# A change to a kernel

A Trainium2 kernel in raw Bass for eight cores. Each change is traced through the code before it is run; then its result is given, and at the end why.

## The inputs

From the reference program:

~~~python
D_MODEL = 1024
BATCH = 4
SEQ = 4096
DEPTH = 1
CHUNK = 64
SSM_INNER = 1024
SSM_HEAD_DIM = 64
SSM_HEADS = SSM_INNER // SSM_HEAD_DIM
SSM_GROUPS = 2
SSM_STATE = 128
SSM_CONV = 4
SSM_CONV_DIM = SSM_INNER + 2 * SSM_GROUPS * SSM_STATE
LRU_WIDTH = 1024
LRU_BLOCKS = 16
LRU_BLOCK = LRU_WIDTH // LRU_BLOCKS
LRU_CONV = 4
LRU_C = 8.0
FFN_DIM = 3072
FFN_CONV = 3
N_BRANCHES = 2
RMS_EPS = 1e-6
IN_SPLITS = (
    SSM_INNER,
    SSM_INNER + SSM_CONV_DIM,
    SSM_INNER + SSM_CONV_DIM + SSM_HEADS,
    SSM_INNER + SSM_CONV_DIM + SSM_HEADS + LRU_WIDTH,
    SSM_INNER + SSM_CONV_DIM + SSM_HEADS + 2 * LRU_WIDTH,
)
N_IN = SSM_INNER + SSM_CONV_DIM + SSM_HEADS + 2 * LRU_WIDTH + N_BRANCHES * D_MODEL
def setup_inputs(seed: int = 0) -> dict:
    key = jax.random.key(seed)
    ks = jax.random.split(key, 32)
    L = DEPTH
    f32 = jnp.float32
    def nrm(k, shape, scale):
        return jax.random.normal(k, shape, f32) * scale
    def gain(k, shape):
        return 1.0 + 0.05 * jax.random.normal(k, shape, f32)
    dt0 = jnp.exp(jax.random.uniform(ks[8], (L, SSM_HEADS), f32, np.log(1e-3), np.log(1e-1)))
    a_c = jax.random.uniform(ks[16], (L, LRU_WIDTH), f32, 0.9, 0.999)
    a0 = a_c ** (1.0 / LRU_C)
    return {
        "x": nrm(ks[0], (BATCH, SEQ, D_MODEL), 1.0),
        "mix_pre_norm": gain(ks[1], (L, D_MODEL)),
        "mix_post_norm": gain(ks[2], (L, D_MODEL)),
        "w_in": nrm(ks[3], (L, D_MODEL, N_IN), D_MODEL ** -0.5),
        "ssm_conv_w": nrm(ks[4], (L, SSM_CONV, SSM_CONV_DIM), SSM_CONV ** -0.5),
        "ssm_conv_b": nrm(ks[5], (L, SSM_CONV_DIM), 0.02),
        "ssm_dt_bias": dt0 + jnp.log(-jnp.expm1(-dt0)),
        "ssm_a_log": jnp.log(jax.random.uniform(ks[6], (L, SSM_HEADS), f32, 1.0, 16.0)),
        "ssm_d": 1.0 + 0.1 * jax.random.normal(ks[7], (L, SSM_HEADS), f32),
        "ssm_norm": gain(ks[9], (L, SSM_INNER)),
        "w_proj_ssm": nrm(ks[10], (L, SSM_INNER, D_MODEL), SSM_INNER ** -0.5),
        "lru_conv_w": nrm(ks[11], (L, LRU_CONV, LRU_WIDTH), LRU_CONV ** -0.5),
        "lru_conv_b": nrm(ks[12], (L, LRU_WIDTH), 0.02),
        "lru_wr": nrm(ks[13], (L, LRU_BLOCKS, LRU_BLOCK, LRU_BLOCK), LRU_BLOCK ** -0.5),
        "lru_br": nrm(ks[14], (L, LRU_BLOCKS, LRU_BLOCK), 0.02),
        "lru_wi": nrm(ks[15], (L, LRU_BLOCKS, LRU_BLOCK, LRU_BLOCK), LRU_BLOCK ** -0.5),
        "lru_bi": nrm(ks[17], (L, LRU_BLOCKS, LRU_BLOCK), 0.02),
        "lru_lambda": jnp.log(a0) - jnp.log1p(-a0),
        "w_proj_lru": nrm(ks[18], (L, LRU_WIDTH, D_MODEL), LRU_WIDTH ** -0.5),
        "gate_b": nrm(ks[19], (L, N_BRANCHES, D_MODEL), 0.02),
        "w_out": nrm(ks[20], (L, D_MODEL, D_MODEL), D_MODEL ** -0.5),
        "ffn_pre_norm": gain(ks[21], (L, D_MODEL)),
        "ffn_post_norm": gain(ks[22], (L, D_MODEL)),
        "w_ffn_up": nrm(ks[23], (L, D_MODEL, 2 * FFN_DIM), D_MODEL ** -0.5),
        "ffn_conv_w": nrm(ks[24], (L, FFN_CONV, 2 * FFN_DIM), FFN_CONV ** -0.5),
        "ffn_conv_b": nrm(ks[25], (L, 2 * FFN_DIM), 0.02),
        "w_ffn_down": nrm(ks[26], (L, FFN_DIM, D_MODEL), FFN_DIM ** -0.5),
    }
~~~

## The kernel

This version passes the check below. Parts that the changes do not touch are left out, as marked.

~~~python
import contextlib
import numpy as np
import ml_dtypes
import concourse.bass as bass
import concourse.mybir as mybir
from concourse.bass_utils import run_bass_kernel_spmd
F32 = mybir.dt.float32
BF16 = mybir.dt.bfloat16
AF = mybir.ActivationFunctionType
ALU = mybir.AluOpType
D = 1024
NIN = 6672
FF = 3072
T = 512
NJ = T // 128
EPS = 1e-6
# ... lines 17 to 23 stand in the diff
XB_LAST = 6
# ... lines 25 to 48 left out
        self.at = {}
        self.known = None
    def up(self, sem, *event, by=1):
        self.n[sem] = self.n.get(sem, 0) + by
        self.at[event] = (sem, self.n[sem])
        return self.sems.get(sem), by
    def same(self, event, as_event):
        self.at[event] = self.at[as_event]
    def on(self, *event):
        if self.known is None:
            return None, 0
        sem, value = self.known[event]
        return self.sems[sem], value
# ... lines 62 to 68 left out
        self.do = engine
        self.past = {}
    def wait_ge(self, sem, value):
        if sem is None or self.past.get(id(sem), 0) >= value:
            return
        self.past[id(sem)] = value
        self.do.wait_ge(sem, value)
SEMS = ["p_norm", "p_in", "p_ssd", "p_lru", "p_mix", "p_ffn",
# ... lines 77 to 82 left out
def build_program():
    nc = bass.Bass("TRN2", target_bir_lowering=False)
    NT = len(MODES)
    NF = MODES.count("F")
    F0 = MODES.index("F")
# ... lines 88 to 93 left out
    dram["w_up"] = nc.dram_tensor("w_up", [D, 2 * FF], F32, kind="ExternalInput").ap()
    dram["w_down"] = nc.dram_tensor("w_down", [FF, D], F32, kind="ExternalInput").ap()
# ... lines 96 to 102 stand in the diff
    wscr = nc.dram_tensor("wscr", [len(GROUPS), 128, 8 * 512], BF16).ap()
    es = contextlib.ExitStack()
    def sb(name, shape, dtype):
# ... lines 106 to 112 stand in the diff
    flag = sb("flag", [128, 1], F32)
    cst = sb("cst", [128, NCST], F32)
    U = tri[:, 0, :]
    G = tri[:, 1, :]
# ... lines 117 to 121 left out
    halo_l = sb("halo_l", [128, 8, 3], F32)
# ... lines 123 to 129 stand in the diff
    h_tok = [sb(f"h_tok{i}", [128, 1024], BF16) for i in range(2)]
# ... lines 131 to 135 left out
    xsT = [regA[:, 4096 + c * T:4096 + (c + 1) * T] for c in range(8)]
# ... lines 137 to 142 left out
    BT = [sb(f"BT{g}", [128, T], BF16) for g in range(2)]
    CT = [sb(f"CT{g}", [128, T], BF16) for g in range(2)]
    B_tok = [sb(f"B_tok{j}", [128, 256], BF16) for j in range(NJ)]
    y_aT = sb("y_aT", [128, 8, T], BF16)
# ... lines 147 to 157 stand in the diff
    xs_dec = sb("xs_dec", [128, 1024], BF16)
    ya_tok = sb("ya_tok", [128, 1024], BF16)
    xsD = sb("xsD", [128, 1024], BF16)
# ... lines 161 to 163 left out
    bank = [pair[i // 2][:, i % 2, :] for i in range(8)]
    bankb = [b.bitcast(BF16) for b in bank]
    resident = {g: slots[g[1]] if g[0] == "xb" else slots[3] if g[1] == 0 else y_aT for g in RESIDENT}
    tally = Tally()
    up, on = tally.up, tally.on
    where = {}
# ... lines 170 to 176 left out
    def hT_of(ti):
        return y_bT if ti in (0, 2) else hT
# ... lines 179 to 203 left out
    def full_chunks(ti):
        return [j for j in range(NJ) if full(ti, j)]
# ... lines 206 to 223 left out
    def pe_program(pe):
        frees = {}
        def take(b, at, *freed):
            for event in frees.get(b, ()):
                pe.wait_ge(*on(*event))
            frees[b] = freed
            where[at] = b
            return bank[b]
        def weights(ti, *g):
            k = len(plan)
            plan.append((ti, g))
            pe.wait_ge(*on("w_in", k))
            return k, slots[k % NSLOT]
# ... lines 237 to 244 left out
        def norm_T(n, ti, j, b):
# ... lines 246 to 252 stand in the diff
            pe.wait_ge(*on("nm_c", 1, ti, NJ - 1))
            pe.wait_ge(*on("wdt"))
            for j in range(NJ):
                for kc in range(8):
                    mm = pe.do.matmul(bank[b][:, j * 16:(j + 1) * 16], hT_of(ti)[:, kc, j * 128:(j + 1) * 128], wdt[:, kc, :],
                                      start=(kc == 0), stop=(kc == 7))
            mm.then_inc(*up("p_norm", "dt", ti))
# ... lines 260 to 266 stand in the diff
                    pe.do.matmul(bank[b][:, 64 + j * 16:80 + j * 16], G, adt[:, j, :], start=True, stop=not later)
                    for i in later:
                        pe.do.matmul(bank[b][:, 64 + j * 16:80 + j * 16], ONES, adt[:, i, :], start=False, stop=(i == later[-1]))
# ... lines 270 to 275 stand in the diff
                b = 2 * (i % 4) + u % 2
# ... lines 277 to 281 left out
            mm.then_inc(*up("p_in", "xb", ti, u0))
        def lx_pair(ti, p, w, pr):
            for ch in (2 * p, 2 * p + 1):
                b = 2 * pr + ch % 2
                take(b, ("lx", ti, ch), ("lx_free", ti, 2 * p))
# ... lines 287 to 293 stand in the diff
            pe.wait_ge(*on("xcb", ti, ch))
            pe.do.matmul(bank[2 * pr], bd[:, ch, :], xcb[ch % 2][:], start=True, stop=True)
            pe.do.matmul(bank[2 * pr + 1], bd[:, 8 + ch, :], xcb[ch % 2][:], start=True, stop=True).then_inc(*up("p_lru", "ri", ti, ch))
        def ly_pair(ti, p, w, pr):
            cs = last_cols(ti)
            for ch in (2 * p, 2 * p + 1):
# ... lines 300 to 323 stand in the diff
            b = 4 + ssd_k[0] % 4
# ... lines 325 to 327 left out
        def front(ti, j):
            js = slice(j * 128, (j + 1) * 128)
            b = ssd_bank(("cb", ti, j), ("cb_m", ti, j))
            for g in range(2):
                mm = pe.do.matmul(bank[b][:, g * 128:(g + 1) * 128], BT[g][:, js], CT[g][:, js], start=True, stop=True)
# ... lines 333 to 341 stand in the diff
            for g in range(2):
                b = ssd_bank(("st", ti, s, g), ("st_a", ti, s, g))
                for j in js:
                    pe.wait_ge(*on("xs_dec", ti, j))
                    rhs = xs_dec if full(ti, j) else xs_tok[j]
                    mm = pe.do.matmul(bank[b], B_tok[j][:, g * 128:(g + 1) * 128], rhs[:, g * 512:(g + 1) * 512],
                                      start=(j == js[0]), stop=(j == js[-1]))
                mm.then_inc(*up("p_ssd", "st", ti, s, g))
        def y_off(ti, j):
            js = slice(j * 128, (j + 1) * 128)
            pe.wait_ge(*on(*state_before(ti, j)))
            for g in range(2):
                b = ssd_bank(("yo", ti, j, g), ("yo_m", ti, j, g))
                pe.do.matmul(bank[b], CT[g][:, js], ssm_state_bf[:, g * 512:(g + 1) * 512],
                             start=True, stop=True).then_inc(*up("p_ssd", "yo", ti, j, g))
        def y_diag(ti, j):
            pe.wait_ge(*on("xdt", ti, j))
# ... lines 359 to 365 stand in the diff
                                      start=False, stop=(e8 == 7))
                mm.then_inc(*up("p_ssd", "yd", ti, j, g))
        def y_T(ti, j):
# ... lines 369 to 375 stand in the diff
            n = cs.stop - cs.start
            for k in range(2):
                take(2 * pr + k, ("mg", ti, m, k), ("mg_t", ti, m))
                mm = fm(bank[2 * pr + k][:, 0:n], w, 256 * k + (m % 2) * 128, hT_of(ti), cs)
            mm.then_inc(*up("p_mix", "mg", ti, m))
        def projections(ti, m, w, pr):
            cs = last_cols(ti)
            n = cs.stop - cs.start
            for k, y_T_ in ((0, y_aT), (1, y_bT)):
                take(2 * pr + k, ("mp", ti, m, k), ("mp_m", ti, m))
                mm = fm(bank[2 * pr + k][:, 0:n], w, 256 * k + (m % 2) * 128, y_T_, cs)
            mm.then_inc(*up("p_mix", "mp", ti, m))
        def w_out(ti):
            k0, w0 = weights(ti, "wo", 0)
# ... lines 390 to 399 left out
        def prefix_tile(ti, mode):
# ... lines 401 to 403 left out
            lx_pair(ti, 1, kept("lx", 0), 3)
# ... lines 405 to 412 stand in the diff
                        ly_pair(ti, p, w, p % 2)
# ... lines 414 to 423 left out
            if mode == "S":
# ... lines 425 to 429 left out
                norm_T(1, ti + 1, 3, 5)
# ... lines 431 to 436 stand in the diff
            y_off(ti, 3)
# ... lines 438 to 440 left out
            for m in range(9):
                if m < 8:
                    if m % 2 == 0:
                        gk, gw = weights(ti, "mg", m // 2)
# ... lines 445 to 447 left out
                if m > 0:
                    if m % 2 == 1:
                        pk, pw = weights(ti, "mp", m // 2)
# ... lines 451 to 458 left out
            for c in range(24):
                if c % 4 == 0:
                    gk, gw = weights(ti, "ug", c // 4)
# ... lines 462 to 474 left out
        def own_tile(ti):
            for h in (2, 0, 1):
                k, w = weights(ti, "xb", h)
                for i, (u0, u1) in enumerate(XB_PAIRS):
# ... lines 479 to 534 stand in the diff
                norm_T(2, ti, j, 2 * j)
            pe.wait_ge(*on("nm_c", 2, ti, NJ - 1))
            for c in range(24):
                if c % 4 == 0:
                    gk, gw = weights(ti, "ug", c // 4)
# ... lines 540 to 573 left out
        for ti, mode in enumerate(MODES):
# ... lines 575 to 578 left out
    def act_program(act):
        def ACT(out, in_, func, **kw):
            return act.do.activation(out=out, in_=in_, func=func, **kw)
# ... lines 582 to 635 left out
        def xb_out(ti, i):
            u0, u1 = XB_PAIRS[i]
            if MODES[ti] == "S" and u0 == 10:
                tally.same(("xb_fn", ti, u1), ("xb_free", ti, u0))
                return
            for u in (u0, u1):
                act.wait_ge(*on("xb_tap", ti, u, 2))
                dst = xsT[u] if u < 8 else BT[u - 8][:] if u < 10 else CT[u - 10][:]
                ACT(dst, xb_acc(u), AF.Silu).then_inc(*up("a_in", "xb_fn", ti, u))
# ... lines 645 to 694 left out
        def ly_out(ti, p):
            cs = last_cols(ti)
            for ch in (2 * p, 2 * p + 1):
                act.wait_ge(*on("ly", ti, ch))
                ACT(y_bT[:, ch, cs], bank[where["ly", ti, ch]][:, 0:cs.stop - cs.start], AF.Gelu_apprx_tanh).then_inc(*up("a_in", "ly_g", ti, ch))
        def gates_out(ti, m):
# ... lines 701 to 714 left out
            mm.then_inc(*up("a_mix", "mg_t", ti, m))
# ... lines 716 to 725 stand in the diff
            if full(ti, js[-1]):
                act.wait_ge(*on("yo", ti, js[-1], 1))
            ACT(ssm_state_bf[:], ssm_state[:], AF.Copy).then_inc(*up("a_ssd", "st_b", ti, s))
# ... lines 729 to 738 left out
        def y_T_out(ti, j):
            act.wait_ge(*on("yT", ti, j))
            if MODES[ti] == "H":
                act.wait_ge(*on("cv", GID["lx", 1]))
            ACT(y_aT[:, :, j * 128:(j + 1) * 128], bankb[where["yT", ti, j]].rearrange("p (c t) -> p c t", t=128),
                AF.Copy).then_inc(*up("a_ssd", "yT_c", ti, j))
# ... lines 745 to 813 left out
        def own_tile(ti):
            i_f = ti - F0
            if i_f == 0:
                act.wait_ge(*on("flagged"))
                ACT(ssm_state_bf[:], ssm_state[:], AF.Copy).then_inc(*up("a_ssd", "st_flag"))
            for i in range(6):
# ... lines 820 to 857 stand in the diff
                    wo_r(ti, j)
# ... lines 859 to 863 left out
            for c in range(25):
                if c < 24:
# ... lines 866 to 871 stand in the diff
                    for k in range(2):
# ... lines 873 to 880 stand in the diff
                    ACT(a, a, AF.Gelu_apprx_tanh).then_inc(*up("a_ffn", "ff_g", ti, c - 1))
            act.wait_ge(*on("edge_v", ti))
            ACT(edge_t[:, 0, :, 0, :], edge_t[:, 0, :, 0, :], AF.Gelu_apprx_tanh).then_inc(*up("a_ffn", "edge_g", ti))
# ... lines 884 to 893 left out
                    decays_out(ti + 1)
# ... lines 895 to 901 stand in the diff
        norm_r(1, 0, range(NJ))
        act.wait_ge(*on("const"))
        ACT(cst[:, C_A:C_A + 16], rowb[:, R_ALOG:R_ALOG + 16], AF.Exp).then_inc(*up("a_const", "alog"))
        ACT(cst[:, C_SP:C_SP + 8], cvec[:, O_LAM:O_LAM + 8], AF.Exp, scale=-1.0).then_inc(*up("a_const", "lam0"))
# ... lines 906 to 912 left out
        for ti, mode in enumerate(MODES):
# ... lines 914 to 917 left out
    def dve_program(dve):
        def TT(out, a, b, op):
            return dve.do.tensor_tensor(out=out, in0=a, in1=b, op=op)
        def STT(out, a, s, b, op0, op1):
            return dve.do.scalar_tensor_tensor(out=out, in0=a, scalar=s, in1=b, op0=op0, op1=op1)
# ... lines 923 to 929 left out
        def norm_out(ti, j):
            dve.wait_ge(*on("nm_t", 1, ti, j))
            dve.do.tensor_copy(out=hT[:, :, j * 128:(j + 1) * 128],
                               in_=bankb[where["nm", 1, ti, j]].rearrange("p (c t) -> p c t", t=128)).then_inc(*up("v_norm", "nm_c", 1, ti, j))
        def dt_bias(ti):
            dve.wait_ge(*on("dt", ti))
            TT(dtv[:, :, :], bank[where["dt", ti]][:, 0:64].rearrange("p (j e) -> p j e", e=16),
               rowb[:, R_DTB:R_DTB + 16].unsqueeze(1).broadcast_to([128, 4, 16]), ALU.add).then_inc(*up("v_norm", "dt_b", ti))
# ... lines 938 to 944 stand in the diff
        def conv(st, ti, u0, acc, hc, woff, sem):
            both = (u0, u0 + 1)
            dve.wait_ge(*on(st + "_in", ti, u0))
            for u in both:
                TT(acc(u)[:, 0:3], acc(u)[:, 0:3], hc[:, u, :], ALU.add).then_inc(*up(sem, st + "_pre", ti, u))
# ... lines 950 to 962 left out
        def lx_conv(ti, p):
            conv("lx", ti, 2 * p, xcf, hc_l, O_CWL, "v_lru")
# ... lines 965 to 987 left out
        def lru_ix(ti, p):
            for ch in (2 * p, 2 * p + 1):
                dve.wait_ge(*on("lx_t", ti, ch))
                dve.wait_ge(*on("xcb", ti, ch))
                STT(lru_i(ch), lru_i(ch), 1.0, xcf(ch), ALU.add, ALU.mult).then_inc(*up("v_lru", "lx_ix", ti, ch))
        def lru_b(ti, p):
            for ch in (2 * p, 2 * p + 1):
                dve.wait_ge(*on("lx_m", ti, ch))
                dve.wait_ge(*on("lx_ix", ti, ch))
                TT(lru_i(ch), lru_i(ch), lru_r(ch), ALU.mult).then_inc(*up("v_lru", "lx_b", ti, ch))
# ... lines 998 to 1006 left out
        def lru_y(ti, p):
            cs = last_cols(ti)
# ... lines 1009 to 1012 left out
        def mask(ti, j):
            dve.wait_ge(*on("cb", ti, j))
            TT(cbTm[j % 2][:, :, :], bank[where["cb", ti, j]][:, 0:256].rearrange("p (g l) -> p g l", l=128),
               U.unsqueeze(1).broadcast_to([128, 2, 128]), ALU.mult).then_inc(*up("v_ssd", "cb_m", ti, j))
        def mix_weights(ti, j):
            dve.wait_ge(*on("cb_m", ti, j))
            dve.wait_ge(*on(*MT_by[j % 2]))
# ... lines 1020 to 1034 stand in the diff
                dve.wait_ge(*on("yo_m", ti, j, g))
                TT(ybuf[:, gs], ybuf[:, gs], bank[where["yd", ti, j, g]], ALU.add).then_inc(*up("v_ssd", "yd_a", ti, j, g))
            dve.wait_ge(*on("yd_a", ti, j, 1))
            dve.wait_ge(*on("z_s", ti, j, 1))
# ... lines 1039 to 1069 left out
        def prefix_tile(ti, mode):
# ... lines 1071 to 1074 left out
                    dve.do.tensor_copy(out=bd[:, :, :], in_=bdf).then_inc(*up("v_const", "bd"))
# ... lines 1076 to 1100 left out
            if mode == "S":
# ... lines 1102 to 1110 left out
                decays(ti + 1)
# ... lines 1112 to 1122 stand in the diff
            y_norm(ti, 3)
# ... lines 1124 to 1132 left out
                dve.do.tensor_scalar(out=t, in0=t, scalar1=flag[:, 0:1], scalar2=None, op0=ALU.mult).then_inc(*up("v_ssd", "flagged"))
# ... lines 1134 to 1138 left out
            decays(ti + 1)
# ... lines 1140 to 1165 stand in the diff
                merge(ti, m)
# ... lines 1167 to 1208 left out
            for j in DOWN_J:
                dve.wait_ge(*on("dn_w", ti, 1, j))
                for h, dw in ((0, dw0[j]), (1, dw1(j))):
                    xs = x_tok[j][:, h * 512:(h + 1) * 512]
                    STT(xs, dw, stat[:, R_DN + j:R_DN + j + 1], xs, ALU.mult, ALU.add).then_inc(*up("v_ffn", "out", ti, j))
        h_by = [("ready",), ("ready",)]
        state_by = [("ready",)]
# ... lines 1216 to 1227 stand in the diff
        dve.wait_ge(*on("cst"))
        dve.wait_ge(*on("ready"))
# ... lines 1230 to 1234 left out
        for ti, mode in enumerate(MODES):
# ... lines 1236 to 1239 left out
    def pool_program(pool):
# ... lines 1241 to 1249 left out
        def TT(out, a, b, op):
            return pool.do.tensor_tensor(out=out, in0=a, in1=b, op=op)
# ... lines 1252 to 1265 left out
        def before(ti):
# ... lines 1267 to 1270 left out
            else:
                s, l = ("xb_in", ti - 1, XB_LAST), ("lx_in", ti - 1, 6)
# ... lines 1273 to 1285 stand in the diff
            TT(heads(xsD[:, :]), heads(xs_tok[j]), per_head(rowb[:, R_D:R_D + 16], 16), ALU.mult).then_inc(*up("g_ssd", "xsD", ti, j))
            pool.wait_ge(*on(*mult_by[j % 2]))
            TT(heads(xdt[j % 2][:, :]), heads(xs_tok[j]), per_head(dtv[:, j, :], 16), ALU.mult).then_inc(*up("g_ssd", "xdt", ti, j))
            mult_by[j % 2] = ("yd", ti, j, 1)
            xsD_by[0] = ("yd", ti, j, 1)
        def lru_keep(ti, p):
            for ch in (2 * p, 2 * p + 1):
# ... lines 1293 to 1299 stand in the diff
            bias = cvec[:, O_CBF:O_CBF + 48].rearrange("p (g c k) -> p c g k", g=2, k=1).broadcast_to([128, 24, 2, 2])
            pool.wait_ge(*on("f_in", ti, 23))
# ... lines 1302 to 1313 left out
        pool.do.dma_start(out=wdt[:, :, :], in_=w_view[:, :, 2560:2576]).then_inc(*up("d_wdt", "wdt", by=16))
# ... lines 1315 to 1323 left out
        for t in (ssm_state, ssm_state_bf, lru_h):
# ... lines 1325 to 1337 stand in the diff
        for ti, mode in enumerate(MODES):
            if mode != "F":
                lru_keep(ti, 0)
                lru_keep(ti, 1)
                if mode == "S":
                    lru_keep(ti, 2)
                    lru_keep(ti, 3)
# ... lines 1345 to 1362 stand in the diff
                before(ti + 1)
            edges(ti)
    def sp_program(sp):
        def load_x(ti, j, dst, sem, event):
            sp.do.dma_start(out=dst, in_=dram["x"][ti * T + j * 128:ti * T + (j + 1) * 128, :]).then_inc(*up(f"{sem}{j}", event, ti, j, by=16))
        def store(ti):
            o = (ti - F0) * T
# ... lines 1370 to 1376 stand in the diff
        sp.do.dma_start(out=rowb[:], in_=d_rowb).then_inc(*up("d_const", "const", by=16))
        sp.do.dma_start(out=bdf, in_=d_bd).then_inc(*up("d_bd", "bd_in", by=16))
        for ti in range(F0 - 1):
# ... lines 1380 to 1390 left out
        for k, (ti, g) in enumerate(plan):
# ... lines 1392 to 1425 left out
    tally.known, tally.at, tally.n = tally.at, {}, {}
    where.clear()
    plan.clear()
    tally.sems = {name: es.enter_context(nc.semaphore(name)) for name in SEMS}
# ... lines 1430 to 1438 left out
def prep_shared(inp):
    f = np.float32
    g = lambda k: np.asarray(inp[k], dtype=f)[0]
    sh = {}
# ... lines 1443 to 1451 left out
        for ch in range(8):
# ... lines 1453 to 1483 left out
    rb[:, R_DTB:R_DTB + 16] = g("ssm_dt_bias")[None]
# ... lines 1485 to 1491 stand in the diff
    tri[:, 1, :] = (k[:, None] > k[None, :])
# ... lines 1493 to 1495 left out
def kernel(**inputs):
    x = np.asarray(inputs["x"], dtype=np.float32)
    B, S, _ = x.shape
    sh = prep_shared(inputs)
# ... lines 1500 to 1515 left out
~~~

## The check

Each version is built for the chip and then run in the instruction-level simulator with its race detector on. The run must end, and the outputs must be finite and agree with the reference within bounds. A version can fail by a data race, a semaphore race, a deadlock, NaN or inf, wrong values, a read of memory that it has not written, or a refusal by the build. The simulator fills memory that was never written with NaN and refuses most reads of bytes that still belong to an earlier tile.

## Change 1, to the kernel above

~~~diff
--- before.py
+++ after.py
@@ -17,7 +17,7 @@
 NSLOT = 4
 O_CWS, O_CBS, O_CWL, O_CBL, O_BR, O_BI, O_LAM, O_GB, O_CWF, O_CBF, NCV = 0, 48, 60, 92, 100, 108, 116, 124, 140, 284, 332
 R_PN1, R_PN2, R_SN, R_W1, R_W2, R_DTB, R_ALOG, R_D, NRB = 0, 1024, 2048, 3072, 4096, 5120, 5136, 5152, 5168
-C_A, C_C4, C_C8, C_SP, C_HB, C_HG, C_LNH, C_EPS, C_EPS4, NCST = 0, 16, 24, 32, 40, 56, 72, 73, 74, 75
+C_A, C_C4, C_C8, C_SP, C_HB, C_HG, C_LNH, C_EPS, C_EPS4, C_A8, NCST = 0, 16, 24, 32, 40, 56, 72, 73, 74, 75, 203
 Q_N1, R_N1, Q_N2, R_N2, Q_O, R_O, Q_G, R_G, Q_D, S_D, R_DN, NST = 0, 4, 8, 12, 16, 20, 24, 32, 40, 48, 52, 56
 MODES = ["S", "S", "S", "H", "F", "F", "F", "F"]
 XB_PAIRS = [(8, 9), (10, 11), (0, 1), (2, 3), (4, 5), (6, 7)]
@@ -96,7 +96,7 @@
     d_bd = nc.dram_tensor("bd", [128, 16, 128], F32, kind="ExternalInput").ap()
     d_cvec = nc.dram_tensor("cvec", [128, NCV], F32, kind="ExternalInput").ap()
     d_rowb = nc.dram_tensor("rowb", [128, NRB], F32, kind="ExternalInput").ap()
-    d_ident = nc.dram_tensor("ident", [128, 128], BF16, kind="ExternalInput").ap()
+    d_ident = nc.dram_tensor("ident", [128, 288], BF16, kind="ExternalInput").ap()
     d_tri = nc.dram_tensor("tri", [128, 3, 128], F32, kind="ExternalInput").ap()
     d_flag = nc.dram_tensor("flag", [128, 1], F32, kind="ExternalInput").ap()
     d_out = nc.dram_tensor("out", [NF * T, D], F32, kind="ExternalOutput").ap()
@@ -106,7 +106,11 @@
         return es.enter_context(nc.sbuf_tensor("s_" + name, list(shape), dtype))
     cvec = sb("cvec", [128, NCV], F32)
     rowb = sb("rowb", [128, NRB], F32)
-    ident = sb("ident", [128, 128], BF16)
+    consts = sb("ident", [128, 288], BF16)
+    ident = consts[:, 0:128]
+    pick = consts[:, 128:144]
+    drop = consts[:, 144:160]
+    never = consts[:, 160:288]
     tri = sb("tri", [128, 3, 128], F32)
     bd = sb("bd", [128, 16, 128], BF16)
     wdt = sb("wdt", [128, 8, 16], BF16)
@@ -123,7 +127,7 @@
     hc_s = sb("hc_s", [128, 12, 3], F32)
     hc_l = sb("hc_l", [128, 8, 3], F32)
     hc_t = sb("hc_t", [128, 2, 12, 3], F32)
-    edge = sb("edge", [128, NF + 1, 24, 2, 4], F32)
+    edge = sb("edge", [128, 2, 24, 2, 4], F32)
     edge_t = sb("edge_t", [128, 3, 24, 2, 2], F32)
     slots = [sb(f"slot{i}", [128, 8, 512], BF16) for i in range(NSLOT)]
     x_tok = [sb(f"x_tok{j}", [128, 1024], F32) for j in range(NJ)]
@@ -147,11 +151,13 @@
     gen = sb("gen", [128, 12, T], F32)
     xcb = [sb(f"xcb{i}", [128, T], BF16) for i in range(2)]
     dtv = sb("dtv", [128, 4, 16], F32)
-    adt = sb("adt", [128, 4, 16], F32)
     dec = sb("dec", [128, 4, 16], F32)
     exb = sb("exb", [128, 3, 4, 16], F32)
-    ue = [sb(f"ue{i}", [128, 4, 128], F32) for i in range(2)]
-    exps = [sb(f"exps{i}", [128, 4, 128], F32) for i in range(2)]
+    exps = [sb(f"exps{i}", [128, 4, 128], F32) for i in range(4)]
+    adt8 = exps[1]
+    adt = adt8[:, :, 0:16]
+    left = exps[0][:, :, :].rearrange("p j l -> p (j l)")
+    acsT = sb("acsT", [128, T], BF16)
     MT = [sb(f"MT{i}", [128, 16, 128], BF16) for i in range(2)]
     cbTm = [sb(f"cbTm{i}", [128, 2, 128], F32) for i in range(2)]
     ybuf = sb("ybuf", [128, 1024], F32)
@@ -246,7 +252,7 @@
             take(b, ("nm", n, ti, j), ("nm_c", n, ti, j))
             pe.wait_ge(*on("nm_h", n, ti, j))
             for kc in range(8):
-                mm = pe.do.transpose(bankb[b][:, kc * 128:(kc + 1) * 128], h_tok[j % 2][:, kc * 128:(kc + 1) * 128], ident[:])
+                mm = pe.do.transpose(bankb[b][:, kc * 128:(kc + 1) * 128], h_tok[j % 2][:, kc * 128:(kc + 1) * 128], ident)
             mm.then_inc(*up("p_norm", "nm_t", n, ti, j))
         def dt_in(ti, b):
             take(b, ("dt", ti), ("dt_b", ti))
@@ -260,7 +266,7 @@
         def decays(ti, b):
             take(b, ("cs", ti), ("cs_e", ti))
             pe.wait_ge(*on("dt_a", ti))
-            pe.do.matmul(bank[b][:, 0:64], U, adt[:, :, :].rearrange("p j e -> p (j e)"), start=True, stop=True)
+            pe.do.matmul(bank[b][:, 0:64].rearrange("p (j e) -> p j e", e=16), U, adt, start=True, stop=True)
             for s, js in enumerate(segments(ti)):
                 for j in js:
                     later = [i for i in js if i > j]
@@ -270,6 +276,13 @@
                 for j in js:
                     mm = pe.do.matmul(bank[b][:, 128 + s * 16:144 + s * 16], ONES, adt[:, j, :], start=(j == js[0]), stop=(j == js[-1]))
             mm.then_inc(*up("p_norm", "cs", ti))
+        def sums(ti, b):
+            take(b, ("at", ti), ("at_r", ti))
+            pe.wait_ge(*on("dt_a", ti))
+            js = full_chunks(ti)
+            for j in js:
+                mm = pe.do.matmul(bank[b][:, j * 128:(j + 1) * 128], adt8[:, j, :], U, start=True, stop=True)
+            mm.then_inc(*up("p_norm", "at", ti))
         def xb_pair(ti, i, w):
             u0, u1 = XB_PAIRS[i]
             for u in (u0, u1):
@@ -287,7 +300,7 @@
                 mm = fm(bank[b], w, (ch % 4) * 128, hT_of(ti), slice(0, T))
             mm.then_inc(*up("p_in", "lx", ti, 2 * p))
         def ri(ti, ch):
-            pr = ch % 2
+            pr = ch % 2 if MODES[ti] != "F" else 1 - ch % 2
             take(2 * pr, ("ri", ti, ch), ("lx_t", ti, ch))
             take(2 * pr + 1, ("ri1", ti, ch), ("lx_t", ti, ch))
             pe.wait_ge(*on("bd"))
@@ -300,24 +313,21 @@
                 b = 2 * pr + ch % 2
                 take(b, ("ly", ti, ch), ("ly_g", ti, ch))
                 fm(bank[b][:, 0:cs.stop - cs.start], w, (ch % 4) * 128, hT_of(ti), cs).then_inc(*up("p_in", "ly", ti, ch))
-        def z_half(ti, h, banks):
-            k, w = weights(ti, "z", h)
-            for i, j in enumerate(full_chunks(ti)):
-                b = banks[i % len(banks)]
-                take(b, ("z", ti, j, h), ("z_s", ti, j, h))
-                for kc in range(8):
-                    mm = pe.do.matmul(bank[b], hT_of(ti)[:, kc, j * 128:(j + 1) * 128], w[:, kc, :], start=(kc == 0), stop=(kc == 7))
-                mm.then_inc(*up("p_in", "z", ti, j, h))
+        def z_chunk(ti, j, h, k, w, b):
+            take(b, ("z", ti, j, h), ("z_s", ti, j, h))
+            for kc in range(8):
+                mm = pe.do.matmul(bank[b], hT_of(ti)[:, kc, j * 128:(j + 1) * 128], w[:, kc, :], start=(kc == 0), stop=(kc == 7))
+            mm.then_inc(*up("p_in", "z", ti, j, h))
             tally.same(("w_free", k), ("z", ti, j, h))
         def to_tokens(ti, j, b):
             take(b, ("xst", ti, j), ("xs_c", ti, j))
             pe.wait_ge(*on("xb_fn", ti, XB_LAST + 1))
             for c in range(8):
-                mm = pe.do.transpose(bankb[b][:, c * 128:(c + 1) * 128], xsT[c][:, j * 128:(j + 1) * 128], ident[:])
+                mm = pe.do.transpose(bankb[b][:, c * 128:(c + 1) * 128], xsT[c][:, j * 128:(j + 1) * 128], ident)
             mm.then_inc(*up("p_ssd", "xst", ti, j))
             take(b + 1, ("bt", ti, j), ("b_c", ti, j))
             for g in range(2):
-                mm = pe.do.transpose(bankb[b + 1][:, g * 128:(g + 1) * 128], BT[g][:, j * 128:(j + 1) * 128], ident[:])
+                mm = pe.do.transpose(bankb[b + 1][:, g * 128:(g + 1) * 128], BT[g][:, j * 128:(j + 1) * 128], ident)
             mm.then_inc(*up("p_ssd", "bt", ti, j))
         ssd_k = [0]
         def ssd_bank(at, *freed):
@@ -333,9 +343,14 @@
             mm.then_inc(*up("p_ssd", "cb", ti, j))
             for q in range(4):
                 b = ssd_bank(("sg", ti, j, q), ("sg_e", ti, j, q))
-                pe.wait_ge(*on("ue", ti, j, q))
+                pe.wait_ge(*on("at_l", ti))
+                sg = bank[b].rearrange("p (e l) -> p e l", l=128)
+                pe.do.matmul(sg, ident, never.unsqueeze(1).broadcast_to([128, 4, 128]), start=True, stop=False)
+                pe.do.matmul(sg, acsT[:, js], drop[:, q * 4:(q + 1) * 4].unsqueeze(2).broadcast_to([128, 4, 128]),
+                             start=False, stop=False)
                 for e4 in range(4):
-                    mm = pe.do.matmul(bank[b][:, e4 * 128:(e4 + 1) * 128], G, ue[q % 2][:, e4, :], start=True, stop=True)
+                    mm = pe.do.matmul(bank[b][:, e4 * 128:(e4 + 1) * 128], pick[:, q * 4 + e4:q * 4 + e4 + 1].broadcast_to([128, 128]), acsT[:, js],
+                                      start=False, stop=(e4 == 3))
                 mm.then_inc(*up("p_ssd", "sg", ti, j, q))
         def state_in(ti, s):
             js = segments(ti)[s]
@@ -359,7 +374,7 @@
             for g in range(2):
                 b = ssd_bank(("yd", ti, j, g), ("yd_a", ti, j, g))
                 pe.wait_ge(*on("MT", ti, j, 2 * g + 1))
-                pe.do.matmul(bank[b], ident[:], xsD[:, g * 512:(g + 1) * 512], start=True, stop=False)
+                pe.do.matmul(bank[b], ident, xsD[:, g * 512:(g + 1) * 512], start=True, stop=False)
                 for e8 in range(8):
                     e = g * 8 + e8
                     mm = pe.do.matmul(bank[b][:, e8 * 64:(e8 + 1) * 64], MT[j % 2][:, e, :], xdt[j % 2][:, e * 64:(e + 1) * 64],
@@ -369,7 +384,7 @@
             b = ssd_bank(("yT", ti, j), ("yT_c", ti, j))
             pe.wait_ge(*on("ya", ti, j, 1))
             for kc in range(8):
-                mm = pe.do.transpose(bankb[b][:, kc * 128:(kc + 1) * 128], ya_tok[:, kc * 128:(kc + 1) * 128], ident[:])
+                mm = pe.do.transpose(bankb[b][:, kc * 128:(kc + 1) * 128], ya_tok[:, kc * 128:(kc + 1) * 128], ident)
             mm.then_inc(*up("p_ssd", "yT", ti, j))
         def gates(ti, m, w, pr):
             cs = last_cols(ti)
@@ -405,8 +420,9 @@
             for j in range(NJ):
                 to_tokens(ti, j, 2 * (j % 2))
             if mode == "H":
-                z_half(ti, 0, (0,))
-                z_half(ti, 1, (1,))
+                for h in range(2):
+                    k, w = weights(ti, "z", h)
+                    z_chunk(ti, 3, h, k, w, h)
                 for h in range(2):
                     k, w = weights(ti, "ly", h)
                     for p in (2 * h, 2 * h + 1):
@@ -431,6 +447,7 @@
                 dt_in(ti + 1, 6)
                 decays(ti + 1, 7)
                 return
+            sums(ti, ssd_k[0] % 4 + 4)
             front(ti, 3)
             ri(ti, 6)
             ri(ti, 7)
@@ -479,56 +496,65 @@
                     if u0 // 4 == h:
                         xb_pair(ti, i, w)
                         tally.same(("w_free", k), ("xb", ti, u0))
+            k, w = weights(ti, "z", 0)
+            for j in range(NJ):
+                z_chunk(ti, j, 0, k, w, 7 - j % 2)
             lk, lw = weights(ti, "lx", 0)
             lx_pair(ti, 0, lw, 2)
-            z_half(ti, 0, (6, 7, 0, 1))
+            sums(ti, 6)
+            k, w = weights(ti, "z", 1)
             for j in range(NJ):
-                to_tokens(ti, j, 2)
-            z_half(ti, 1, (6, 7, 0, 1))
+                to_tokens(ti, j, 2 - 2 * (j % 2))
+                z_chunk(ti, j, 1, k, w, 7 - j % 2)
+            yk, yw = weights(ti, "ly", 0)
+            ly_pair(ti, 0, yw, 1)
             front(ti, 0)
-            for r in range(4):
-                y_off(ti, r)
-                y_diag(ti, r)
-                ri(ti, 2 * r)
-                ri(ti, 2 * r + 1)
+            gk, gw = weights(ti, "mg", 0)
+            gates(ti, 0, gw, 0)
+            ri(ti, 0)
+            ri(ti, 1)
+            y_off(ti, 0)
+            y_diag(ti, 0)
+            for r in range(3):
                 state_in(ti, r)
                 if r == 1:
                     lk, lw = weights(ti, "lx", 1)
-                if r < 3:
-                    lx_pair(ti, r + 1, lw, 0)
-                    if r != 1:
-                        tally.same(("w_free", lk), ("lx", ti, 2 * r + 2))
-                if r % 2 == 0:
-                    yk, yw = weights(ti, "ly", r // 2)
-                ly_pair(ti, r, yw, 1)
-                tally.same(("w_free", yk), ("ly", ti, 2 * r + 1))
-                if r % 2 == 0:
-                    gk, gw = weights(ti, "mg", r // 2)
-                gates(ti, r, gw, 1)
-                tally.same(("w_free", gk), ("mg", ti, r))
-                if r > 0:
-                    y_T(ti, r - 1)
-                if r < 3:
-                    front(ti, r + 1)
+                lx_pair(ti, r + 1, lw, 0)
+                tally.same(("w_free", lk), ("lx", ti, 2 * r + 2))
+                front(ti, r + 1)
+                if r == 1:
+                    yk, yw = weights(ti, "ly", 1)
+                ly_pair(ti, r + 1, yw, 1)
+                tally.same(("w_free", yk), ("ly", ti, 2 * r + 3))
+                if r == 1:
+                    gk, gw = weights(ti, "mg", 1)
+                gates(ti, r + 1, gw, 0)
+                tally.same(("w_free", gk), ("mg", ti, r + 1))
+                y_off(ti, r + 1)
+                y_T(ti, r)
+                ri(ti, 2 * r + 2)
+                ri(ti, 2 * r + 3)
+                y_diag(ti, r + 1)
+            state_in(ti, 3)
             k2, w2 = weights(ti, "mg", 2)
             gates(ti, 4, w2, 0)
             gates(ti, 5, w2, 1)
             tally.same(("w_free", k2), ("mg", ti, 5))
+            k3, w3 = weights(ti, "mg", 3)
+            gates(ti, 6, w3, 2)
             y_T(ti, 3)
+            gates(ti, 7, w3, 0)
+            tally.same(("w_free", k3), ("mg", ti, 7))
             pe.wait_ge(*on("yT_c", ti, 3))
             pe.wait_ge(*on("lx_yb", ti, 7))
             k0, w0 = weights(ti, "mp", 0)
-            projections(ti, 0, w0, 2)
-            k3, w3 = weights(ti, "mg", 3)
-            gates(ti, 6, w3, 0)
-            projections(ti, 1, w0, 3)
+            projections(ti, 0, w0, 3)
+            projections(ti, 1, w0, 2)
             tally.same(("w_free", k0), ("mp", ti, 1))
-            gates(ti, 7, w3, 1)
-            tally.same(("w_free", k3), ("mg", ti, 7))
             for m in range(2, 8):
                 if m % 2 == 0:
                     pk, pw = weights(ti, "mp", m // 2)
-                projections(ti, m, pw, 2 + m % 2)
+                projections(ti, m, pw, 3 - m % 2)
                 tally.same(("w_free", pk), ("mp", ti, m))
             w_out(ti)
             for j in range(NJ):
@@ -716,10 +742,10 @@
         def seg_exps(ti, j):
             for q in range(4):
                 act.wait_ge(*on("sg", ti, j, q))
-                act.wait_ge(*on(*exps_by[q % 2]))
-                ACT(exps[q % 2][:, :, :], bank[where["sg", ti, j, q]].rearrange("p (e l) -> p e l", l=128),
+                act.wait_ge(*on(*exps_by[q]))
+                ACT(exps[q][:, :, :], bank[where["sg", ti, j, q]].rearrange("p (e l) -> p e l", l=128),
                     AF.Exp).then_inc(*up("a_ssd", "sg_e", ti, j, q))
-                exps_by[q % 2] = ("MT", ti, j, q)
+                exps_by[q] = ("MT", ti, j, q)
         def state_out(ti, s):
             act.wait_ge(*on("st_a", ti, s, 1))
             js = segments(ti)[s]
@@ -820,38 +846,39 @@
                 xb_in(ti, i)
                 if i > 0:
                     xb_out(ti, i - 1)
-            lx_in(ti, 0)
-            xb_out(ti, 5)
             for j in range(NJ):
                 z_out(ti, j, 0)
+            xb_out(ti, 5)
+            lx_in(ti, 0)
             for j in range(NJ):
                 xs_out(ti, j)
-            for j in range(NJ):
                 z_out(ti, j, 1)
             lx_cast(ti, 0)
+            ly_out(ti, 0)
+            gates_out(ti, 0)
+            lru_gates(ti, 0)
             seg_exps(ti, 0)
             for r in range(4):
-                lru_gates(ti, r)
+                lru_exps(ti, r)
                 if r < 3:
                     lx_in(ti, r + 1)
-                ly_out(ti, r)
-                gates_out(ti, r)
-                if r > 0:
-                    y_T_out(ti, r - 1)
                 y_square(ti, r)
-                lru_exps(ti, r)
                 y_r(ti, r)
                 if r < 3:
+                    seg_exps(ti, r + 1)
                     state_out(ti, r)
                     lx_cast(ti, r + 1)
-                    seg_exps(ti, r + 1)
-                elif ti + 1 < NT:
-                    state_out(ti, r)
+                    ly_out(ti, r + 1)
+                    gates_out(ti, r + 1)
+                    y_T_out(ti, r)
+                    lru_gates(ti, r + 1)
             gates_out(ti, 4)
             gates_out(ti, 5)
             y_T_out(ti, 3)
             gates_out(ti, 6)
             gates_out(ti, 7)
+            if ti + 1 < NT:
+                state_out(ti, 3)
             for j in range(NJ + 2):
                 if j < NJ:
                     wo_out(ti, j)
@@ -866,6 +893,8 @@
                     act.wait_ge(*on("f", ti, c))
                     if c < 4:
                         act.wait_ge(*on("wo_x", ti, NJ - 1))
+                        if i_f > 0:
+                            act.wait_ge(*on("ff_fix", ti - 1))
                     else:
                         act.wait_ge(*on("ff_f", ti, c - 4))
                     ps = pair[c % 4]
@@ -873,8 +902,8 @@
                         o = (k * 24 + c) * 3
                         ACT(f_acc(c, k), ps[:, k, :], AF.Identity, scale=cvec[:, O_CWF + o + 2:O_CWF + o + 3],
                             bias=cvec[:, O_CBF + k * 24 + c:O_CBF + k * 24 + c + 1])
-                    ACT(edge[:, i_f, c, :, 2:4], ps[:, :, 0:2], AF.Copy)
-                    ACT(edge[:, i_f + 1, c, :, 0:2], ps[:, :, T - 2:T], AF.Copy).then_inc(*up("a_ffn", "f_in", ti, c))
+                    ACT(edge[:, i_f % 2, c, :, 2:4], ps[:, :, 0:2], AF.Copy)
+                    ACT(edge[:, (i_f + 1) % 2, c, :, 0:2], ps[:, :, T - 2:T], AF.Copy).then_inc(*up("a_ffn", "f_in", ti, c))
                 if c > 0:
                     a = f_acc(c - 1, 0)
                     act.wait_ge(*on("f_tap", ti, c - 1, 0, 1))
@@ -895,7 +924,7 @@
             act.wait_ge(*on("dn_s", ti))
             rstd(S_D, R_DN, NJ, C_EPS, "a_ffn", "dn_r", ti)
         junk_by = [("ready",)]
-        exps_by = [("ready",), ("ready",)]
+        exps_by = [("ready",)] * 4
         act.wait_ge(*on("ready"))
         for j in range(NJ):
             norm_in(1, 0, j)
@@ -938,7 +967,28 @@
         def dt_a(ti):
             dve.wait_ge(*on("dt_l", ti))
             dve.wait_ge(*on("cst"))
-            TT(adt[:, :, :], dtv[:, :, :], cst[:, C_A:C_A + 16].unsqueeze(1).broadcast_to([128, 4, 16]), ALU.mult).then_inc(*up("v_norm", "dt_a", ti))
+            dve.wait_ge(*on(*adt_by[0]))
+            if MODES[ti] == "S":
+                TT(adt, dtv[:, :, :], cst[:, C_A:C_A + 16].unsqueeze(1).broadcast_to([128, 4, 16]), ALU.mult).then_inc(*up("v_norm", "dt_a", ti))
+                adt_by[0] = ("cs", ti)
+            else:
+                TT(adt8[:, :, :].rearrange("p j (k e) -> p j k e", e=16), dtv[:, :, :].unsqueeze(2).broadcast_to([128, 4, 8, 16]),
+                   cst[:, C_A8:C_A8 + 128].rearrange("p (k e) -> p k e", e=16).unsqueeze(1).broadcast_to([128, 4, 8, 16]),
+                   ALU.mult).then_inc(*up("v_norm", "dt_a", ti))
+                adt_by[0] = ("MT", ti, NJ - 1, 3)
+        def split(ti):
+            js = slice(full_chunks(ti)[0] * 128, T)
+            ps = bank[where["at", ti]]
+            dve.wait_ge(*on("at", ti))
+            dve.wait_ge(*on(*split_by[0]))
+            dve.do.tensor_copy(out=acsT[:, js], in_=ps[:, js]).then_inc(*up("v_norm", "at_h", ti))
+            dve.wait_ge(*on("at_h", ti))
+            TT(left[64:128, js], ps[64:128, js], acsT[64:128, js], ALU.subtract).then_inc(*up("v_norm", "at_r", ti))
+            dve.wait_ge(*on("at_r", ti))
+            dve.do.tensor_copy(out=acsT[64:128, js], in_=left[64:128, js]).then_inc(*up("v_norm", "at_m", ti))
+            dve.wait_ge(*on("at_m", ti))
+            TT(acsT[96:128, js], left[96:128, js], acsT[96:128, js], ALU.subtract).then_inc(*up("v_norm", "at_l", ti))
+            split_by[0] = ("MT", ti, NJ - 1, 3)
         def decays(ti):
             dve.wait_ge(*on("cs_e", ti))
             TT(dec[:, :, :], dtv[:, :, :], exb[:, 1, :, :], ALU.mult).then_inc(*up("v_norm", "dec", ti))
@@ -1020,15 +1070,16 @@
             MT_by[j % 2] = ("yd", ti, j, 1)
             for q in range(4):
                 dve.wait_ge(*on("sg_e", ti, j, q))
-                TT(MT[j % 2][:, q * 4:(q + 1) * 4, :], exps[q % 2][:, :, :],
+                TT(MT[j % 2][:, q * 4:(q + 1) * 4, :], exps[q][:, :, :],
                    cbTm[j % 2][:, q // 2, :].unsqueeze(1).broadcast_to([128, 4, 128]), ALU.mult).then_inc(*up("v_ssd", "MT", ti, j, q))
-        def y_sum(ti, j):
+        def y_scale(ti, j):
             dve.wait_ge(*on(*ybuf_by[0]))
             for g in range(2):
                 gs = slice(g * 512, (g + 1) * 512)
                 dve.wait_ge(*on("yo", ti, j, g))
                 TT(heads(ybuf[:, gs]), heads(bank[where["yo", ti, j, g]]), per_head(exb[:, 0, j, g * 8:(g + 1) * 8], 8),
                    ALU.mult).then_inc(*up("v_ssd", "yo_m", ti, j, g))
+        def y_sum(ti, j):
             for g in range(2):
                 gs = slice(g * 512, (g + 1) * 512)
                 dve.wait_ge(*on("yd", ti, j, g))
@@ -1112,11 +1163,13 @@
                 return
             lru_y(ti, 2)
             xs_decay(ti, 3)
+            split(ti)
             mask(ti, 3)
             mix_weights(ti, 3)
             lru_ix(ti, 3)
             lru_b(ti, 3)
             lru_scan(ti, 3)
+            y_scale(ti, 3)
             y_sum(ti, 3)
             state(ti, 1)
             lru_y(ti, 3)
@@ -1140,26 +1193,29 @@
         def own_tile(ti):
             for i in range(6):
                 xb_conv(ti, i)
+            split(ti)
             lx_conv(ti, 0)
             for j in range(NJ):
                 b_out(ti, j)
             mask(ti, 0)
             xs_decay(ti, 0)
+            y_scale(ti, 0)
             mix_weights(ti, 0)
             for r in range(4):
+                lru_ix(ti, r)
+                state(ti, r)
                 y_sum(ti, r)
                 if r < 3:
-                    lx_conv(ti, r + 1)
-                lru_ix(ti, r)
-                state(ti, r)
+                    mask(ti, r + 1)
                 lru_b(ti, r)
                 if r < 3:
-                    mask(ti, r + 1)
+                    lx_conv(ti, r + 1)
                 lru_scan(ti, r)
                 if r < 3:
                     xs_decay(ti, r + 1)
                 y_norm(ti, r)
                 if r < 3:
+                    y_scale(ti, r + 1)
                     mix_weights(ti, r + 1)
                 lru_y(ti, r)
             for m in range(8):
@@ -1216,12 +1272,18 @@
         xs_dec_by = [("ready",)]
         MT_by = [("ready",), ("ready",)]
         ybuf_by = [("ready",)]
+        adt_by = [("ready",)]
+        split_by = [("ready",)]
         ya_by = [("ready",)]
         dve.wait_ge(*on("const"))
         dve.do.tensor_scalar(out=cst[:, C_HB:C_HB + 16], in0=cvec[:, O_BR:O_BR + 16], scalar1=0.5, scalar2=None, op0=ALU.mult).then_inc(*up("v_const", "c_hb"))
         dve.do.tensor_scalar(out=cst[:, C_HG:C_HG + 16], in0=cvec[:, O_GB:O_GB + 16], scalar1=0.5, scalar2=None, op0=ALU.mult).then_inc(*up("v_const", "c_hg"))
         dve.wait_ge(*on("alog"))
         dve.do.tensor_scalar(out=cst[:, C_A:C_A + 16], in0=cst[:, C_A:C_A + 16], scalar1=-1.0, scalar2=None, op0=ALU.mult).then_inc(*up("v_const", "c_a"))
+        dve.wait_ge(*on("c_a"))
+        dve.wait_ge(*on("ready"))
+        for k in (0, 4, 6):
+            dve.do.tensor_copy(out=cst[:, C_A8 + 16 * k:C_A8 + 16 * k + 16], in_=cst[:, C_A:C_A + 16]).then_inc(*up("v_const", "c_a8"))
         dve.wait_ge(*on("lam"))
         dve.do.tensor_scalar(out=cst[:, C_C4:C_C4 + 8], in0=cst[:, C_SP:C_SP + 8], scalar1=-4.0, scalar2=None, op0=ALU.mult).then_inc(*up("v_const", "c_4"))
         dve.do.tensor_scalar(out=cst[:, C_C8:C_C8 + 8], in0=cst[:, C_SP:C_SP + 8], scalar1=-8.0, scalar2=None, op0=ALU.mult).then_inc(*up("v_const", "cst"))
@@ -1273,13 +1335,6 @@
             taps = [("xb_tap", ti - 1, 7, 2), ("lx_tap", ti - 1, 7, 2)] if ti > 0 else []
             before_tile("hc_s", ti, halo_s, hc_s, 12, O_CWS, s, *taps)
             before_tile("hc_l", ti, halo_l, hc_l, 8, O_CWL, l)
-        def ues(ti, j, qs):
-            pool.wait_ge(*on("dt_a", ti))
-            for q in qs:
-                pool.wait_ge(*on(*ue_by[q % 2]))
-                TT(ue[q % 2][:, :, :], U.unsqueeze(1).broadcast_to([128, 4, 128]),
-                   adt[:, j, q * 4:(q + 1) * 4].unsqueeze(2).broadcast_to([128, 4, 128]), ALU.mult).then_inc(*up("g_ssd", "ue", ti, j, q))
-                ue_by[q % 2] = ("sg", ti, j, q)
         def mults(ti, j):
             pool.wait_ge(*on("xs_c", ti, j))
             pool.wait_ge(*on(*xsD_by[0]))
@@ -1293,7 +1348,7 @@
                 pool.wait_ge(*on("lx_sc", ti, ch))
                 pool.do.tensor_copy(out=lru_h[:, ch:ch + 1], in_=xcf(ch)[:, T - 1:T]).then_inc(*up("g_lru", "lx_hc", ti, ch))
         def edges(ti):
-            e = edge[:, ti - F0, :, :, :]
+            e = edge[:, (ti - F0) % 2, :, :, :]
             def tap(k):
                 w = cvec[:, O_CWF:O_CWF + 144].rearrange("p (g c k) -> p c g k", g=2, k=3)
                 return w[:, :, :, k:k + 1].broadcast_to([128, 24, 2, 2])
@@ -1325,13 +1380,13 @@
             pool.do.memset(t[:], 0.0).then_inc(*up("g_const", "zero0"))
         for t in (halo_s, halo_l):
             pool.do.memset(t[:, :, :], 0.0).then_inc(*up("g_const", "zero0"))
+        pool.do.memset(cst[:, C_A8:C_A8 + 128], 0.0).then_inc(*up("g_const", "zero0"))
         pool.do.memset(cst[:, C_EPS:C_EPS + 1], EPS).then_inc(*up("g_const", "zero0"))
         pool.do.memset(cst[:, C_EPS4:C_EPS4 + 1], 4.0 * EPS).then_inc(*up("g_const", "zero0"))
         pool.do.memset(cst[:, C_LNH:C_LNH + 1], float(np.log(0.5))).then_inc(*up("g_const", "ready"))
         pool.wait_ge(*on("ready"))
         mult_by = [("ready",), ("ready",)]
         xsD_by = [("ready",)]
-        ue_by = [("ready",), ("ready",)]
         pool.wait_ge(*on("const"))
         before(0)
         convert(8)
@@ -1345,18 +1400,15 @@
                     before(ti + 1)
                     convert(8)
                     continue
-                ues(ti, 3, (0, 1, 2, 3))
                 mults(ti, 3)
                 lru_keep(ti, 2)
                 lru_keep(ti, 3)
                 convert(len(todo))
                 before(ti + 1)
                 continue
-            ues(ti, 0, (0, 1, 2, 3))
             mults(ti, 0)
             for r in range(4):
                 if r < 3:
-                    ues(ti, r + 1, (0, 1, 2, 3))
                     mults(ti, r + 1)
                 lru_keep(ti, r)
             if ti + 1 < NT:
@@ -1370,7 +1422,7 @@
             for j in DOWN_J:
                 sp.wait_ge(*on("out", ti, j))
                 sp.do.dma_start(out=d_out[o + j * 128:o + (j + 1) * 128, :], in_=x_tok[j][:]).then_inc(*up(f"d_o{j}", "stored", ti, j, by=16))
-        for out, in_ in ((flag[:], d_flag), (cvec[:], d_cvec), (ident[:], d_ident), (tri[:, :, :], d_tri)):
+        for out, in_ in ((flag[:], d_flag), (cvec[:], d_cvec), (consts[:], d_ident), (tri[:, :, :], d_tri)):
             sp.do.dma_start(out=out, in_=in_).then_inc(*up("d_const", "const", by=16))
         for j in range(NJ):
             load_x(0, j, x_tok[j][:], "d_x", "x_in")
@@ -1485,7 +1537,14 @@
     rb[:, R_ALOG:R_ALOG + 16] = g("ssm_a_log")[None]
     rb[:, R_D:R_D + 16] = g("ssm_d")[None]
     sh["rowb"] = rb
-    sh["ident"] = np.eye(128).astype(ml_dtypes.bfloat16)
+    ident = np.zeros((128, 288), f)
+    ident[:, 0:128] = np.eye(128)
+    for e in range(16):
+        ident[[e, 64 + e, 96 + e], 128 + e] = 1.0
+        ident[[e, 64 + e, 96 + e], 144 + e] = -1.0
+    k = np.arange(128)
+    ident[:, 160:288] = np.where(k[:, None] > k[None, :], -1e30, 0.0)
+    sh["ident"] = ident.astype(ml_dtypes.bfloat16)
     k = np.arange(128)
     tri = np.zeros((128, 3, 128), f)
     tri[:, 0, :] = (k[:, None] <= k[None, :])
~~~

### Trace

1. The hunks, in order.
- Constants: `C_A8` takes columns 75 to 202 of `cst`.
- `ident` DRAM and SBUF grow to 288 columns, viewed as `ident`, `pick`, `drop`, `never`.
- `edge` shrinks from 5 to 2 tiles.
- `adt` and `ue` go. `exps` grows to 4, with `adt8 = exps[1]` and `left` over `exps[0]`. `acsT` is new.
- PE: `decays` output view, new `sums`, `ri` bank swap for F, `z_chunk`, masked `sg` matmuls, a reordered `own_tile`, changed bank pairs.
- ACT: `seg_exps` over 4 buffers, reordered `own_tile`, `ff_fix` wait, `edge` modulo 2.
- DVE: `dt_a` in two forms, new `split`, `y_scale` out of `y_sum`, reordered loop, `c_a8` copies.
- Pool: `ues` removed, `C_A8` memset, `edge` modulo 2.
- SP and host: `consts` load and contents.

2. Space per partition: minus 256 (`adt`), 4096 (`ue`) and 2304 (`edge`); plus 4096 (`exps`), 1024 (`acsT`), 320 (`consts`) and 512 (`cst`). The net is minus 704 bytes, so it fits wherever the old version did.

3. `C_A8` contents. Pool memsets 128 columns before "ready". DVE waits `c_a` and `ready`, then copies A to k = 0, 4, 6, that is columns 0, 64 and 96. `dt_a` waits `cst`, a later increment on the same `v_const`. The other columns are 0, so `adt8` is fully written and finite for H and F. Pool needs nothing from DVE before "ready", so the moved wait makes no cycle.

4. `sums` values. `adt8[:, j, :]` as lhsT against `U` gives out[m, l] = the sum over k <= l of adt8[k, m]: cumulative sums at rows e, 64+e, 96+e and zeros elsewhere. Each output is a lone `start=True, stop=True` group, so a later clear of the bank's bits destroys no data, as the Trainium skill says that only bits are cleared.

5. `split`. `at_h` rounds all rows. `at_r` puts the remainder of rows 64 to 127 in `left`. `at_m` writes its bf16 rounding. `at_l` turns rows 96 to 127 into the third part. Does any step read its DVE predecessor too early? Waits on `at_h`, `at_r` and `at_m` stand between them. Two SBUF inputs occur only in `at_l`, both starting at partition 96, so no quadrant mismatch arises. `at_r` has one PSUM input. The bank is released on `at_r`, its last reader.

6. `sg`. The first matmul puts -1e30 where m > l over the whole bank with `start=True`. `drop` adds -acs_e(s), and `pick` adds acs_e(l) per 128 columns, none with start. The result is acs(l) - acs(s) where `U` is 1, as the old G/ue product gave. Elsewhere Exp gives 0 and `cbTm` is 0 too. The bf16 products against ±1 are exact, and three parts restore nearly fp32. The zero steps are in free dimensions. For H only columns 384 to 511 of `acsT` are written, and `front(ti, 3)` reads just those.

7. Aliasing `exps[1]`/`adt8`. Can ACT write `exps[1]` while PE still reads it? ACT waits `sg`; PE waited `at_l` before `sg`; `at_l` follows `at`, which follows `decays` and `sums` on PE. That chain also covers `left`. In the other direction `dt_a(ti+1)` waits `("MT", ti, NJ - 1, 3)`, after DVE's last read of every `exps`. `split` waits the same event, and `MT` follows `sg`, so PE is done with `acsT`. `dt_a(3)` waits `("cs", 2)`. Where `dt_a(4)` sits in H is left out.

8. Removed `ues` waits. `mults` read `dtv` after `dt_a`; now it waits `xs_c`. The chain `dt_l`, `dt_a`, PE `decays`, `to_tokens`, `xs_out`, `xs_c` still orders it.

9. `edge`. Tile i writes [i%2] columns 2:4 and [(i+1)%2] columns 0:2. Tile 5 (i=1) thus writes edge[0] 0:2, which `edges(4)` reads. ACT waits `ff_fix(4)` before c = 0, and earlier also `edge_v(4)`. For i=3 edge[0] is overwritten again, after `ff_fix(6)`. The producer of `ff_fix` is left out.

10. Own-tile opening. xb pair 3 holds banks 6,7; z half 0 uses 7,6,7,6, released by `z_out`, which ACT now issues before `xb_out(5)`. `lx` takes 4,5. `sums` takes 6 after `z_s(3,0)`. `z(1,1)` takes 6 after `at_r`, and DVE reaches `split` after `xb_conv(5)`, whose input was taken earlier. `to_tokens` alternates 2,3 and 0,1, freed by `xs_out` and `b_out` in step. No cycle here.

11. First trip, counting ssd banks from idx 0. `cb` is 0 and `sg` are 1 to 4, where idx 4 needs `cb_m`, from DVE `mask(0)`. PE then does `gates(0)`, `ri(0)`, `ri(1)`: ri 0 reuses banks 2,3 after `ly_g`, ri 1 reuses 0,1 after `mg_t`. ACT runs `ly_out`, `gates_out`, `lru_gates`, `seg_exps` in that order, matching. `y_off` (idx 5,6) needs `sg_e` q0,q1. DVE stands in `y_scale(0)` before `mix_weights(0)`: would two `exps` buffers stall? There are now four, so `seg_exps(0)` finishes without MT of this chunk. `y_diag` takes 7,8, `state_in` 9,10 after `yo_m`.

12. Middle trip. `front(1)` is idx 11 to 15: idx 11 needs `yd_a`, from `y_sum(0)`, which DVE does after `state(0)`; idx 15 needs `cb_m(1)`, next on DVE. `y_off(1)` waits `st_b(0)`, which ACT issues after `seg_exps(1)`, whose `sg` are already issued. `y_T(0)` needs `y_norm(0)`, which precedes `y_scale(1)`. ACT's `y_T_out(0)` comes before `lru_gates(1)`, as PE puts `y_T` before `ri(2)`. All orders agree.

13. Last trip. PE issues `gates(6)` on pair 2 (banks 4,5) before `y_T(3)`, whereas ACT issues `y_T_out(3)` before `gates_out(6)`. If `y_T(3)` got bank 4 or 5, it would wait `mg_t(6)` for ever. Each chunk takes 1+4+2+2+2+1 = 12 ssd banks, so an F tile takes 48. Before tile 4, three S tiles with one segment take 6, and H takes 5+2+2+1 plus two segments' 4, making 14: 20, or 0 mod 4. This count rests on segments partly left out. `y_T(3)` is idx 47, bank 7. The cycle does not form.

14. Projections. m=0 uses banks 6,7 after `yT_c(3)`; m=1 uses 4,5 after `mg_t(6)`. Of the readers of swapped banks, those that show index with `where[...]`; those of `z`, `mg`, `ri` and `mp`, among others, are left out, but `take` records each.

15. Weight slots. Tile order is xb2, xb0, xb1, z0, lx0, z1, ly0, mg0, lx1, ly1, mg1, mg2, mg3, mp0. lx1 reuses lx0's slot, free after `lx_pair(1)` at r=0. mg3 needs lx1 and mp0 needs ly1, both freed at r=2. No load waits on a later use.

16. Weighing. No fault was found. The riskiest new access is ACT's write of `exps[1]` over `adt8`, closed by ACT's wait on `sg`, which PE issues after `decays` and `sums`. The nearest deadlock, at `gates(6)`, is avoided by bank 7. Remaining doubt lies in left-out readers of swapped banks. A pass is forecast.

Verdict before the run: it passes the check (chance of passing: 80 in 100).

### Result

The version passed the check. It also gave the right result on a Trainium2 chip.

## Why change 1 passed

A near version produced NaN or inf:

~~~text
NonfiniteError: dt.float32@ps_pair2_set:[[1024, 128], [1, 512]]_acted has 276 nonfinite elements, 0.421142578125%
~~~

From that version to this one (the hunks that bear on the fault; 6 others are left out):

~~~diff
--- before.py
+++ after.py
@@ -97,5 +97,5 @@
     d_cvec = nc.dram_tensor("cvec", [128, NCV], F32, kind="ExternalInput").ap()
     d_rowb = nc.dram_tensor("rowb", [128, NRB], F32, kind="ExternalInput").ap()
-    d_ident = nc.dram_tensor("ident", [128, 160], BF16, kind="ExternalInput").ap()
+    d_ident = nc.dram_tensor("ident", [128, 288], BF16, kind="ExternalInput").ap()
     d_tri = nc.dram_tensor("tri", [128, 3, 128], F32, kind="ExternalInput").ap()
     d_flag = nc.dram_tensor("flag", [128, 1], F32, kind="ExternalInput").ap()
@@ -107,8 +107,9 @@
     cvec = sb("cvec", [128, NCV], F32)
     rowb = sb("rowb", [128, NRB], F32)
-    consts = sb("ident", [128, 160], BF16)
+    consts = sb("ident", [128, 288], BF16)
     ident = consts[:, 0:128]
     pick = consts[:, 128:144]
     drop = consts[:, 144:160]
+    never = consts[:, 160:288]
     tri = sb("tri", [128, 3, 128], F32)
     bd = sb("bd", [128, 16, 128], BF16)
@@ -344,6 +345,8 @@
                 b = ssd_bank(("sg", ti, j, q), ("sg_e", ti, j, q))
                 pe.wait_ge(*on("at_l", ti))
-                pe.do.matmul(bank[b].rearrange("p (e l) -> p e l", l=128), acsT[:, js], drop[:, q * 4:(q + 1) * 4].unsqueeze(2).broadcast_to([128, 4, 128]),
-                             start=True, stop=False)
+                sg = bank[b].rearrange("p (e l) -> p e l", l=128)
+                pe.do.matmul(sg, ident, never.unsqueeze(1).broadcast_to([128, 4, 128]), start=True, stop=False)
+                pe.do.matmul(sg, acsT[:, js], drop[:, q * 4:(q + 1) * 4].unsqueeze(2).broadcast_to([128, 4, 128]),
+                             start=False, stop=False)
                 for e4 in range(4):
                     mm = pe.do.matmul(bank[b][:, e4 * 128:(e4 + 1) * 128], pick[:, q * 4 + e4:q * 4 + e4 + 1].broadcast_to([128, 128]), acsT[:, js],
@@ -1068,6 +1071,6 @@
             for q in range(4):
                 dve.wait_ge(*on("sg_e", ti, j, q))
-                STT(MT[j % 2][:, q * 4:(q + 1) * 4, :], exps[q][:, :, :], 1.0,
-                    cbTm[j % 2][:, q // 2, :].unsqueeze(1).broadcast_to([128, 4, 128]), ALU.min, ALU.mult).then_inc(*up("v_ssd", "MT", ti, j, q))
+                TT(MT[j % 2][:, q * 4:(q + 1) * 4, :], exps[q][:, :, :],
+                   cbTm[j % 2][:, q // 2, :].unsqueeze(1).broadcast_to([128, 4, 128]), ALU.mult).then_inc(*up("v_ssd", "MT", ti, j, q))
         def y_scale(ti, j):
             dve.wait_ge(*on(*ybuf_by[0]))
@@ -1535,9 +1538,11 @@
     rb[:, R_D:R_D + 16] = g("ssm_d")[None]
     sh["rowb"] = rb
-    ident = np.zeros((128, 160), f)
+    ident = np.zeros((128, 288), f)
     ident[:, 0:128] = np.eye(128)
     for e in range(16):
         ident[[e, 64 + e, 96 + e], 128 + e] = 1.0
         ident[[e, 64 + e, 96 + e], 144 + e] = -1.0
+    k = np.arange(128)
+    ident[:, 160:288] = np.where(k[:, None] > k[None, :], -1e30, 0.0)
     sh["ident"] = ident.astype(ml_dtypes.bfloat16)
     k = np.arange(128)
~~~

The place that could most easily break is the half of each `sg` block that the mask later discards. Where m > l, `acs(l) - acs(m)` is positive, because the decay rates are negative, and it can exceed what fp32 `Exp` can hold. This version first issues `pe.do.matmul(sg, ident, never.unsqueeze(1).broadcast_to([128, 4, 128]), start=True, stop=False)`, which puts -1e30 exactly where `np.where(k[:, None] > k[None, :], -1e30, 0.0)` is nonzero. `Exp` then gives 0 there, and the plain multiply by `cbTm` stays finite.

The near version had no `never`; it started the group with the `drop` matmul and clamped after the exponential with `ALU.min` against 1.0. Its message reports 276 nonfinite elements out of 128 x 512 = 65536, or 0.4211 %, under an `_acted` name on `ps_pair2`. That fits one bank-sized `Exp` result of an `sg` block: pair 2 is banks 4 and 5, two of the four that `ssd_bank` deals out, and the lines that differ change what `seg_exps` reads there. The clamp comes one instruction too late for a check on the activation's own output.

The rule comes from the message and the check: NaN or inf in an activation's own result fails. By the code, min(inf, 1.0) times the masked zero would be finite, so harm from the near version on a chip is not shown (not run). This version's right result on a chip is stated.

The trace in hindsight. The forecast was right. Step 6 decided it: it derives -1e30 where m > l and `Exp` giving 0. It did not say why that matters. Its "`cbTm` is 0 too" leaves the mask looking like a second safeguard, whereas the product alone could not remove an inf already produced. Step 16 ranked the `exps[1]` overlay as the riskiest access, while the run of the near version points to overflow. Recounted and right: the net minus 704 bytes, 12 banks per chunk, index 47 on bank 7. Steps 7, 8, 9, 13 and 14 rest partly on left-out lines (the place of `dt_a(4)`, the producers of `xs_c` and `ff_fix`, the segments, the bank readers). The passing run settles those doubts for this program as simulated.

To carry over. When a masked decay is rebuilt as a difference of cumulative sums, check the discarded half before the exponential: it must be kept within what `Exp` can hold there, for example driven very negative as here, since a clamp or mask afterwards comes too late for a check on the activation's output.
